# A change to a kernel

A Trainium2 kernel in raw Bass. Each change is traced through the code before it is run; then its result is given, and at the end why.

## The inputs

From the reference program:

~~~python
D_MODEL = 1024
BATCH = 1
SEQ = 512
DEPTH = 2
N_A_LAYERS = DEPTH // 2
N_B_LAYERS = DEPTH - N_A_LAYERS
GDN_HEADS = 8
GDN_DK = 128
GDN_DV = 128
GDN_QK_WIDTH = GDN_HEADS * GDN_DK
GDN_V_WIDTH = GDN_HEADS * GDN_DV
GDN_CONV = 4
GDN_CHUNK = 64
GDN_IN_WIDTH = 2 * GDN_QK_WIDTH + 2 * GDN_V_WIDTH + 2 * GDN_HEADS
FOX_HEADS = 16
FOX_HD = 64
FOX_WIDTH = FOX_HEADS * FOX_HD
FOX_QBLOCK = 128
KV_WIDTH = 2 * FOX_WIDTH + FOX_HEADS
D_FF = int(math.ceil(8 * D_MODEL / 3 / 256) * 256)
RMS_EPS = 1e-6
DEPTH_2 = 1
CHUNK = 64
ROPE_THETA = 10000.0
NEG_INF = -1e30
A_HEADS = 8
A_HEAD_DIM = 64
A_WIDTH = A_HEADS * A_HEAD_DIM
IDX_HEADS = 8
IDX_DIM = 64
IDX_ROPE_DIM = 32
TOPK_MAX = 256
SPARSE_Q_BLOCK = 32
B_HEADS = 8
B_NOPE_DIM = 64
B_ROPE_DIM = 32
B_QK_DIM = B_NOPE_DIM + B_ROPE_DIM
B_V_DIM = 64
B_WIDTH = B_HEADS * B_V_DIM
Q_LORA = 384
KV_LORA = 256
DENSE_Q_BLOCK = 128
D_MIX = A_WIDTH + B_WIDTH
_drawn_inputs = setup_inputs
def setup_inputs(seed=0):
    out = dict(first_inputs(seed))
    for name, value in second_inputs(seed + 1).items():
        if name != "x":
            out[name + "_2"] = value
    return out
def setup_inputs(seed=0):
    import zlib
    import numpy as np
    out = dict(_drawn_inputs(seed))
    spreads = {}
    factors = {'norm_gain_2': 8.0,
     'a_q_norm_2': 8.0,
     'a_k_norm_2': 8.0,
     'b_q_latent_norm_2': 8.0,
     'b_kv_latent_norm_2': 8.0,
     'w_uq_2': 2.952,
     'b_q_norm_2': 8.0,
     'b_k_norm_2': 8.0}
    for name, (base, spread) in spreads.items():
        noise = np.random.default_rng([zlib.crc32(name.encode()), seed]).standard_normal(out[name].shape)
        drawn = base * np.exp(spread * noise) if base else spread * noise
        out[name] = __import__('jax').numpy.asarray(drawn.astype(out[name].dtype))
    for name, factor in factors.items():
        out[name] = (out[name] * factor).astype(out[name].dtype)
    return out
~~~

## The kernel

This version passes the check below. Parts that the changes do not touch are left out, as marked.

~~~python
import math
from contextlib import ExitStack
import numpy as np
import concourse.bass as bass
from concourse import mybir
F32 = mybir.dt.float32
F32R = mybir.dt.float32r
ALU = mybir.AluOpType
ACT = mybir.ActivationFunctionType
AX_X = mybir.AxisListType.X
P = 128
D = 1024
SEQ = 512
TT = SEQ // P
KT = D // P
# ... lines 16 to 18 left out
DFF = int(math.ceil(8 * D / 3 / 256) * 256)
FT = DFF // P
# ... lines 21 to 23 left out
BQ = BN + BR
# ... lines 25 to 29 left out
STAGES = [("qkv", 12), ("z", 4), ("gout", 4), ("fin0", FT), ("fout0", FT // 2), ("fk", 4), ("fv", 4),
          ("fq", 4), ("fo", 4), ("fin1", FT), ("fout1", FT // 2), ("in2", 8), ("uq", 2), ("ukv", 1),
# ... lines 32 to 46 left out
KB = 1024
# ... lines 48 to 54 left out
AT_ARENA = 132 * KB
def program(nc, x_in, wpack, wba, wf, gains, convw, vecs, consts, masks, out):
    ctx = ExitStack()
    with ctx:
# ... lines 59 to 62 left out
        def sem(name):
            if name not in sems:
                sems[name] = ctx.enter_context(nc.semaphore(name))
            return sems[name]
# ... lines 67 to 77 left out
        PS = ctx.enter_context(nc.psum_tensor("PS", [P, 8, 512], F32))
# ... lines 79 to 89 left out
        w_hi, w_lo, w_used = sem("w_hi"), sem("w_lo"), sem("w_used")
        w_loaded = [sem("w_loaded0"), sem("w_loaded1")]
        def act_split(n, static=None, i=0):
            q = n if static is None else static
            act = nc.scalar
            act.wait_ge(w_loaded[q % 2], 16 * (q // 2 + 1) + 16 * i)
            if q >= 2:
                act.wait_ge(w_used, q - 1 + 2 * i)
# ... lines 98 to 109 left out
        class Norm:
            def __init__(self, turn, nth, nth_stat, g, x_ready, same=None):
                self.x0, self.s0, self.p0 = TT * nth, TT * nth_stat, 2 * TT * turn
# ... lines 113 to 115 left out
                self.T = Turn(turn, lambda t, k: xn[t % 2][:, k * P:(k + 1) * P],
# ... lines 117 to 123 left out
            def dve_xn(self, t):
# ... lines 125 to 134 left out
                if t >= 2:
                    v.wait_ge(sem("turn_ps"), self.p0 + 2 * (t - 1))
# ... lines 137 to 150 left out
            def act(self):
                for t in range(TT + 1):
                    if t < TT and self.same is None:
                        self.act_sq(t)
                        self.act_rt(t)
                    if t:
                        self.T.act_tile(t - 1)
            def dve(self):
                for t in range(TT + 1):
                    if t < TT:
                        self.dve_xn(t)
                    if t:
                        self.T.dve(t - 1)
            def pe_head(self, n, before=None, between=None):
                t, T = nc.tensor, self.T
                for c in range(0, TT, 2):
                    T.pe_tile(c, before)
                    T.pe_tile(c + 1, before)
                    T.tile_done(t, c + 1)
                    for m in range(2):
                        t.wait_ge(w_lo, n + m + 1)
                        feat_tile(n + m, c)
                    if between and c == 0:
                        between()
        class Turn:
            def __init__(self, nth, src, ready):
                self.n0, self.src, self.ready = 2 * TT * nth, src, ready
            def pe_tile(self, t, before=None):
                self.ready(nc.tensor, t)
                if before:
                    before(nc.tensor, t)
                for half in range(2):
                    for k in range(4):
                        last = nc.tensor.transpose(PS[:, 2 * t + half, k * P:(k + 1) * P],
                                                   self.src(t, 4 * half + k), ident)
                    last.then_inc(sem("turn_ps"), 1)
            def pe(self):
                for t in range(TT):
                    self.pe_tile(t)
            def act_tile(self, t):
                for half in range(2):
                    nc.scalar.wait_ge(sem("turn_ps"), self.n0 + 2 * t + half + 1)
                    nc.scalar.activation(hT_hi[:, 4 * half:4 * half + 4, t * P:(t + 1) * P],
                                         PS[:, 2 * t + half, :].rearrange("p (k c) -> p k c", k=4),
                                         ACT.Copy).then_inc(sem("turn_hi"), 1)
            def act(self):
                for t in range(TT):
                    self.act_tile(t)
            def dve(self, t):
                for half in range(2):
                    nc.vector.wait_ge(sem("turn_hi"), self.n0 + 2 * t + half + 1)
                    o = (slice(None), slice(4 * half, 4 * half + 4), slice(t * P, (t + 1) * P))
                    nc.vector.tensor_tensor(hT_lo[o], PS[:, 2 * t + half, :].rearrange("p (k c) -> p k c", k=4),
                                            hT_hi[o].bitcast(F32), ALU.subtract).then_inc(sem("turn_lo"), 1)
            def tile_done(self, eng, t):
                eng.wait_ge(sem("turn_lo"), self.n0 + 2 * t + 2)
            def done(self, eng):
                eng.wait_ge(sem("turn_lo"), self.n0 + 2 * TT)
        def gain_ready(eng, g):
            eng.wait_ge(sem(f"gain{g % 2}_in"), 16 * (g // 2 + 1))
        def gain_load(g, free):
            if free is not None:
                free(nc.sync)
            nc.sync.dma_start(gain[g % 2][:, :], gains[g:g + 1, :].partition_broadcast(P)).then_inc(sem(f"gain{g % 2}_in"), 16)
        class Mix:
            def __init__(self, nth, stage, nslots, g):
                self.n0, self.m0 = TT * nth, (TT - 1) * nth
                self.b, self.ns, self.g = BASE[stage], nslots, g
                self.ss, self.ms, self.rt, self.r = (stat(TT) for _ in range(4))
            def mix_ready(self, eng, t):
                if t < TT - 1:
# ... lines 222 to 230 stand in the diff
                        a, b = first and kk == 0, final and kk == 1
                        for half in range(2):
                            nc.tensor.matmul(PS[:, 2 * t + half, :], lhi(kk, t), whi[q][:, kk * D + half * 512:][:, 0:512],
                                             start=a, stop=False)
                        for half in range(2):
                            nc.tensor.matmul(PS[:, 2 * t + half, :], lhi(kk, t), wlo[q][:, kk * D + half * 512:][:, 0:512],
                                             start=False, stop=False)
                        for half in range(2):
                            last = nc.tensor.matmul(PS[:, 2 * t + half, :], llo(kk, t),
# ... lines 240 to 246 stand in the diff
            def act_rt(self, t):
                nc.scalar.wait_ge(sem("mix_ms"), self.n0 + t + 1)
                nc.scalar.activation(self.rt[:, t:t + 1], self.ms[:, t:t + 1], ACT.Sqrt).then_inc(sem("mix_rt"), 1)
            def dve_x(self, t):
                v = nc.vector
                v.wait_ge(sem("mix_ss"), self.n0 + t + 1)
                v.tensor_scalar(self.ms[:, t:t + 1], self.ss[:, t:t + 1], 1.0 / D, EPS, ALU.mult,
                                ALU.add).then_inc(sem("mix_ms"), 1)
                v.wait_ge(sem("mix_rt"), self.n0 + t + 1)
                v.reciprocal(self.r[:, t:t + 1], self.rt[:, t:t + 1]).then_inc(dve_step, 1)
                stepped()
                if t == 0:
                    gain_ready(v, self.g)
                v.scalar_tensor_tensor(out=mixed[:, :].rearrange("p (a b) -> p a b", a=2),
                                       in0=PS[:, 2 * t:2 * t + 2, :], scalar=self.r[:, t:t + 1],
                                       in1=gain[self.g % 2][:, :].rearrange("p (a b) -> p a b", a=2), op0=ALU.mult,
                                       op1=ALU.mult).then_inc(dve_step, 1)
                stepped()
                v.tensor_tensor(x_sb[:, t, :], x_sb[:, t, :], mixed[:, :], ALU.add).then_inc(sem("mix_x"), 1)
                v.wait_ge(sem("mix_x"), self.n0 + t + 1)
            def x_ready(self, eng, t):
                eng.wait_ge(sem("mix_x"), self.n0 + t + 1)
        CHAIN = ["M0", "N0", "M1", "N1", "S", "T0", "T1", "M2", "M3", "N2", "N3", "T2", "T3"]
        def act_chain(mix, norm, split):
            for kind, *t in CHAIN:
                if kind == "S":
                    act_split(split)
                elif kind == "T":
                    norm.T.act_tile(int(t[0]))
                else:
                    m = mix if kind == "M" else norm
                    m.act_sq(int(t[0]))
                    m.act_rt(int(t[0]))
        def dve_chain(mix, norm):
            step = {"M": mix.dve_x, "N": norm.dve_xn, "T": norm.T.dve}
            for kind, *t in CHAIN:
                if kind != "S":
                    step[kind](int(t[0]))
        def x_loaded(eng, t):
            eng.wait_ge(sem(f"x_in{t}"), 16)
        N0 = Norm(0, 0, 0, 0, x_loaded)
        GOUT = Mix(0, "gout", 4, 1)
        NF0 = Norm(2, 1, 1, 2, GOUT.x_ready)
        FOUT0 = Mix(1, "fout0", FT // 2, 3)
        NKV = Norm(3, 2, 2, 4, FOUT0.x_ready)
        NQ = Norm(4, 3, 0, 5, FOUT0.x_ready, NKV)
        FO = Mix(2, "fo", 4, 6)
        NF1 = Norm(6, 4, 3, 7, FO.x_ready)
        FOUT1 = Mix(3, "fout1", FT // 2, 8)
        N2 = Norm(7, 5, 4, 9, FOUT1.x_ready)
        def feat_slot(q, wait_slot, rhs=None):
            for h in range(2):
                for k in range(KT):
                    w = (slice(None), slice(k * 256 + h * P, k * 256 + (h + 1) * P))
                    o = PS[:, 2 * q + h, :]
                    nc.tensor.matmul(o, whi[q][w], hT_hi[:, k, :], start=(k == 0), stop=False)
                    nc.tensor.matmul(o, whi[q][w], hT_lo[:, k, :], start=False, stop=False)
                    last = nc.tensor.matmul(o, wlo[q][w], hT_hi[:, k, :], start=False, stop=(k == KT - 1))
            last.then_inc(w_used, 1)
        def feat_tile(n, t):
            q, ts = n % 2, slice(t * P, (t + 2) * P)
            for h in range(2):
                for k in range(KT):
                    w = (slice(None), slice(k * 256 + h * P, k * 256 + (h + 1) * P))
                    o = PS[:, 2 * q + h, ts]
                    nc.tensor.matmul(o, whi[q][w], hT_hi[:, k, ts], start=(k == 0), stop=False)
                    nc.tensor.matmul(o, whi[q][w], hT_lo[:, k, ts], start=False, stop=False)
                    last = nc.tensor.matmul(o, wlo[q][w], hT_hi[:, k, ts], start=False, stop=(k == KT - 1))
            if t == TT - 2:
                last.then_inc(w_used, 1)
        def tok_slot(n, k0, nk, cols, bank0, first, final, hi=None, lo=None, tiles=range(TT)):
            hi, lo = hi or hT_hi, lo or hT_lo
            q = n % 2
            for t in tiles:
                for kk in range(nk):
                    w = (slice(None), slice(kk * cols, (kk + 1) * cols))
                    ts = slice(t * P, (t + 1) * P)
                    o = PS[:, bank0 + t, 0:cols]
                    nc.tensor.matmul(o, hi[:, k0 + kk, ts], whi[q][w], start=(first and kk == 0), stop=False)
                    nc.tensor.matmul(o, hi[:, k0 + kk, ts], wlo[q][w], start=False, stop=False)
                    last = nc.tensor.matmul(o, lo[:, k0 + kk, ts], whi[q][w], start=False,
                                            stop=(final and kk == nk - 1))
            if tiles[-1] == TT - 1:
                last.then_inc(w_used, 1)
# ... lines 331 to 346 left out
        def act_qkv_step(i, first):
            for p in range(2):
                nc.scalar.wait_ge(w_used, BASE["qkv"] + p + 1 + 2 * i)
                for h in range(2):
                    if not first:
# ... lines 352 to 359 left out
        def dve_qkv_step(i, first):
            v = nc.vector
            for p in range(2):
                for h in range(2):
                    j = 4 * i + 2 * p + h
                    v.wait_ge(sem("qkv_raw"), j + 1)
                    if not (first and p == 0):
# ... lines 367 to 376 left out
        def small_product(which, bank, done):
            nc.tensor.wait_ge(sem("ws_lo"), 1)
            o = PS[0:16, bank, :]
            for k in range(KT):
# ... lines 381 to 383 left out
                last = nc.tensor.matmul(o, wslo[w], hT_hi[:, k, :], start=False, stop=(k == KT - 1))
            last.then_inc(sem(done), 1)
        def turn_logits(bank, nth):
            nc.tensor.wait_ge(sem("logitT"), nth)
            for t in range(TT):
                last = nc.tensor.transpose(PS[:, bank, t * 16:(t + 1) * 16], logitT[:, t * P:(t + 1) * P], ident[0:16, 0:16])
            last.then_inc(sem("logits"), 1)
        sqb = [b[:, 0:SEQ] for b in cva] + [b[:, 0:SEQ] for b in cvb]
        def pe_sums(j0, j1):
            for j in range(j0, j1):
                nc.tensor.wait_ge(sem("qk_sq"), j + 1)
                for c in range(TT):
                    last = nc.tensor.matmul(PS[:, 6, c * 16 + j:c * 16 + j + 1], sqb[j % 6][:, c * P:(c + 1) * P],
                                            ones[:, 0:1], start=True, stop=True)
                last.then_inc(sem("qk_ss"), 1)
        def pe_z():
# ... lines 400 to 409 left out
            for c in range(TT):
                tok_slot(b + 3, 4, 4, 512, 0, False, True, tiles=[c])
# ... lines 412 to 421 left out
        def act_z():
            b, a = BASE["z"], nc.scalar
            act_split(b + 2)
            a.wait_ge(w_used, b + 2)
# ... lines 426 to 441 left out
            a.wait_ge(w_used, b + 4)
# ... lines 443 to 524 left out
        def group(name, b, hf, lhsT, rhs, transpose=False):
            for j in range(4):
                h = 4 * hf + j
                o = PS[:, b + hf, j * P:(j + 1) * P]
                if transpose:
                    last = nc.tensor.transpose(o, lhsT(h), ident)
                else:
                    last = nc.tensor.matmul(o, lhsT(h), rhs(h), start=True, stop=True)
            last.then_inc(sem("g_" + name), 1)
# ... lines 534 to 701 left out
                        v.tensor_tensor(B["X"][:, hs(hf), :], B["X"][:, hs(hf), :], bank(2 + hf),
                                        ALU.subtract).then_inc(sem("g_X"), 1)
                    gl(v, "XTm", c, l, hf)
                    v.tensor_tensor(B["XT"][:, hs(hf), :], B["XT"][:, hs(hf), :], bank(4 + hf),
                                    ALU.subtract).then_inc(sem("g_XT"), 1)
                for hf in range(2):
                    if l < LEVELS:
                        gx(v, "X", c, l, hf)
                    gl(v, "XT", c, l, hf)
            for hf in range(2):
                if c:
                    g1(v, "KS", c, hf)
                    v.tensor_tensor(B["r"][:, hs(hf), :], bank(6 + hf), bt(beG[:, c, hs(hf)], HB),
                                    ALU.mult).then_inc(sem("g_ks"), 1)
                    g1(v, "ks", c, hf)
                    v.tensor_tensor(B["r"][:, hs(hf), :], B["bv"][:, hs(hf), :], B["r"][:, hs(hf), :],
                                    ALU.subtract).then_inc(sem("g_r"), 1)
            for hf in range(2):
                if c:
                    g1(v, "QS", c, hf)
                    v.tensor_tensor(B["A"][:, hs(hf), :], bank(2 + hf), bt(rqeG[:, c, hs(hf)], HB),
                                    ALU.mult).then_inc(sem("g_oq"), 1)
                gw(v, "O2", c, hf)
                v.tensor_tensor(B["Aqk"][:, hs(hf), :], bank(4 + hf), bt(rqs[:, c, hs(hf)], HB),
                                ALU.mult).then_inc(sem("g_o2"), 1)
                gw(v, "o2", c, hf)
                if c:
                    g1(v, "oq", c, hf)
                    v.tensor_tensor(B["Aqk"][:, hs(hf), :], B["Aqk"][:, hs(hf), :], B["A"][:, hs(hf), :],
                                    ALU.add).then_inc(sem("g_o"), 1)
            if c < TT - 1:
                for hf in range(2):
                    gw(v, "SU", c, hf)
                    if c:
                        v.tensor_tensor(B["S"][:, hs(hf), :], B["S"][:, hs(hf), :], bt(eL[:, c, hs(hf)], HB),
                                        ALU.mult).then_inc(dve_step, 1)
                        stepped()
                        v.tensor_tensor(B["S"][:, hs(hf), :], B["S"][:, hs(hf), :], bank(6 + hf),
                                        ALU.add).then_inc(sem("g_S"), 1)
                    else:
                        v.tensor_copy(B["S"][:, hs(hf), :], bank(6 + hf)).then_inc(sem("g_S"), 1)
            v.wait_ge(sem("g_osq"), c + 1)
            v.tensor_reduce(oss[:, :], B["A"][:, :, :], AX_X, ALU.add).then_inc(dve_step, 1)
            stepped()
            v.tensor_scalar(oms[:, :], oss[:, :], 1.0 / GD, EPS, ALU.mult, ALU.add).then_inc(sem("g_oms"), 1)
            v.wait_ge(sem("g_ort"), c + 1)
            v.reciprocal(orr[:, :], ort[:, :]).then_inc(dve_step, 1)
            stepped()
            v.tensor_tensor(B["Aqk"][:, :, :], B["Aqk"][:, :, :], bt(orr[:, :], [P, GH, P]),
                            ALU.mult).then_inc(dve_step, 1)
            stepped()
            v.wait_ge(sem("g_gz"), c + 1)
            zc = zs[:, c, :].rearrange("p (h d) -> p h d", h=GH)
            v.tensor_tensor(zc, zc, B["Aqk"][:, :, :], ALU.mult).then_inc(sem("g_og"), 1)
        GT = Turn(1, lambda t, k: zs[:, t, k * P:(k + 1) * P], lambda eng, t: eng.wait_ge(sem("g_og"), TT))
        act_sb = at("act_sb", AT_ARENA, [P, FT, SEQ])
        ahi = [at(f"ahi{i}", AT_ARENA + 44 * KB + 4 * KB * i, [P, 2, SEQ], F32R) for i in range(2)]
        alo = [at(f"alo{i}", AT_ARENA + 52 * KB + 4 * KB * i, [P, 2, SEQ], F32R) for i in range(2)]
        sil = [at(f"sil{i}", AT_ARENA + 60 * KB + 2 * KB * i, [P, SEQ]) for i in range(2)]
        NP = FT // 2
        class Ffn:
            def __init__(self, l, norm, mix, after):
                self.norm, self.mix, self.next = norm, mix, after
                self.b, self.c = BASE[f"fin{l}"], BASE[f"fout{l}"]
                self.p0, self.h0 = FT * l, NP * l
            def pe(self):
                t = nc.tensor
                self.norm.pe_head(self.b)
                def step(i):
                    for p in range(2):
                        t.wait_ge(w_lo, self.b + p + 1 + 2 * i)
                        t.wait_ge(sem("ffn_prod"), self.p0 + 2 * i + p - 1)
# ... lines 774 to 796 stand in the diff
                a = nc.scalar
                def step(i, first, cut=False):
                    for p in range(2):
                        a.wait_ge(w_used, self.b + p + 1 + 2 * i)
                        if not first:
                            a.wait_ge(sem("ffn_prod"), self.p0 + 2 * i + p - 1)
# ... lines 803 to 812 stand in the diff
                        self.hi_of(2 + p, i)
                act_split(self.c + NP - 1)
                self.hi_of(NP - 1)
                act_split(self.c + NP)
                act_chain(self.mix, self.next, self.c + NP + 1)
            def dve(self):
                v = nc.vector
                def step(i):
                    for p in range(2):
# ... lines 822 to 835 stand in the diff
                dve_chain(self.mix, self.next)
        F0 = Ffn(0, NF0, FOUT0, NKV)
        F1 = Ffn(1, NF1, FOUT1, N2)
        class Attention:
            def __init__(self, before, heads, q, k, v, mask, out, pbuf, ptbuf, after=None, ready=None, copies="vector"):
                self.q, self.k, self.v, self.mask, self.out = q, k, v, mask, out
                self.pbuf, self.ptbuf, self.after, self.ready, self.copies = pbuf, ptbuf, after, ready, copies
                self.groups = [(i, b) for i in range(TT - 1, -1, -1) for b in range(heads // 8)]
                self.units = [(g, i, 8 * b + j) for g, (i, b) in enumerate(self.groups) for j in range(8)]
                self.nm, self.rs, self.ri = stat(4), stat(TT * heads), stat(TT * heads)
                self.u0 = sum(len(a.units) for a in before)
                self.g0 = sum(len(a.groups) for a in before)
            def obank(self, g):
                return 4 + (self.g0 + g) % 2
            def ring(self, u):
                n = (self.u0 + u) % 3
                return (0, 1, 6)[n], (2, 3, 7)[n], n
            def pe_scores(self, u):
                t = nc.tensor
                g, i, h = self.units[u]
                if self.u0 + u >= 3:
                    t.wait_ge(sem("at_exp"), self.u0 + u - 2)
                if self.ready and h % 8 == 0 and i:
                    self.ready(i)
                full, m = self.mask(i)
                b, q = self.ring(u)[0], self.q(h, i)
                n, d = (i + 1) * P, i * P
                if full:
                    t.matmul(PS[:, b, 0:n].rearrange("p (j c) -> p j c", c=P), q, self.k(h, 0, i + 1), start=True, stop=False)
                    t.matmul(PS[:, b, 0:n], identr[:, :], m, start=False, stop=True).then_inc(sem("at_score"), 1)
                else:
                    if i:
                        t.matmul(PS[:, b, 0:d].rearrange("p (j c) -> p j c", c=P), q, self.k(h, 0, i), start=True, stop=True)
                    t.matmul(PS[:, b, d:n], q, self.k(h, i, i + 1), start=True, stop=False)
                    t.matmul(PS[:, b, d:n], ident, m, start=False, stop=True).then_inc(sem("at_score"), 1)
            def pe_turn(self, u):
                t = nc.tensor
                _, i, h = self.units[u]
                t.wait_ge(sem("at_exp"), self.u0 + u + 1)
                if self.u0 + u >= 3:
                    t.wait_ge(sem("at_pt"), self.u0 + u - 2)
                _, b, m = self.ring(u)
                for j in range(i + 1):
                    last = t.transpose(PS[:, b, j * P:(j + 1) * P], self.pbuf[m][:, j * P:(j + 1) * P], ident)
                last.then_inc(sem("at_turned"), 1)
            def pe_values(self, u):
                t = nc.tensor
                g, i, h = self.units[u]
                t.wait_ge(sem("at_pt"), self.u0 + u + 1)
                if h % 8 == 0 and self.g0 + g >= 2:
                    t.wait_ge(sem("at_out"), self.g0 + g - 1)
                c = (h % 8) * 64
                for j in range(i + 1):
                    last = t.matmul(PS[:, self.obank(g), c:c + 64], self.ptbuf[self.ring(u)[2]][:, j * P:(j + 1) * P],
                                    self.v(h, j), start=(j == 0), stop=(j == i))
                last.then_inc(sem("at_pv"), 1)
            def pe(self):
                n = len(self.units)
                for u in range(n + 3):
                    if u < n:
                        self.pe_scores(u)
                    if 2 <= u < n + 2:
                        self.pe_turn(u - 2)
                    if u >= 3:
                        self.pe_values(u - 3)
            def exp(self, u):
                a = nc.scalar
                a.wait_ge(sem("at_max"), self.u0 + u + 1)
                if self.u0 + u >= 3:
                    a.wait_ge(sem("at_turned"), self.u0 + u - 2)
                n = (self.units[u][1] + 1) * P
# ... lines 907 to 979 left out
        def act_heads(stage, dst, scale):
            b = BASE[stage]
            for m in range(4):
                nc.scalar.wait_ge(w_used, b + m + 1)
# ... lines 984 to 987 left out
        def dve_heads(stage, dst, scale):
            b = BASE[stage]
            for m in range(4):
                nc.vector.wait_ge(w_used, b + m + 1)
# ... lines 992 to 998 left out
        def pe_foxproj():
            t = nc.tensor
            NKV.pe_head(BASE["fk"])
            pe_heads("fk")
            b = BASE["fv"]
            for cb in range(2):
                if cb:
                    t.wait_ge(sem("heads_a"), 8)
                    t.wait_ge(sem("heads_v"), 8)
                for m in range(2):
                    t.wait_ge(w_lo, b + 2 * cb + m + 1)
                    tok_slot(b + 2 * cb + m, 4 * m, 4, 512, 4 - 4 * cb, m == 0, m == 1)
            t.wait_ge(sem("fv"), 1)
            small_product(1, 4, "f_logits")
            turn_logits(6, 2)
            def sum_gates():
                t.wait_ge(sem("lf"), 1)
                for j in range(TT):
                    last = t.matmul(PS[0:16, 5, j * P:SEQ], lf[:, j, :], const("upto")[:, 0:SEQ - j * P], start=(j == 0),
                                    stop=(j == TT - 1), skip_group_check=True)
                last.then_inc(sem("c_sum"), 1)
            NQ.pe_head(BASE["fq"], foxproj_free, sum_gates)
            pe_heads("fq")
        def act_foxproj():
            a = nc.scalar
            act_heads("fk", KA, 1.0)
            b = BASE["fv"]
            for cb in range(2):
                act_split(b + 2 * cb + 2)
                a.wait_ge(w_used, b + 2 * cb + 2)
                a.activation(FV[:, :, cb * 512:(cb + 1) * 512], PS[:, 4 - 4 * cb:8 - 4 * cb, :],
                             ACT.Copy).then_inc(sem("fv"), 1)
                act_split(b + 2 * cb + 3)
            a.wait_ge(sem("f_logits"), 1)
            a.activation(logitT[:, :], PS[0:16, 4, :], ACT.Copy).then_inc(sem("logitT"), 1)
            a.wait_ge(sem("fna"), 1)
            a.activation(fe[:, :, :], fna[:, :, :], ACT.Exp).then_inc(gate_a, 1)
            a.wait_ge(gate_a, 6)
            a.activation(fln[:, :, :], fe[:, :, :], ACT.Ln, bias=1.0).then_inc(gate_a, 1)
            NQ.T.act_tile(0)
            NQ.T.act_tile(1)
            a.wait_ge(sem("c_sum"), 1)
            a.activation(crow[0][:, :], PS[0:16, 5, :], ACT.Copy).then_inc(sem("c_rows"), 1)
            a.activation(crow[1][:, :], PS[0:16, 5, :], ACT.Copy, scale=-1.0).then_inc(sem("c_rows"), 1)
            NQ.T.act_tile(2)
            NQ.T.act_tile(3)
            act_heads("fq", QA, FD ** -0.5)
        def dve_foxproj():
            v = nc.vector
            dve_heads("fk", KA, 1.0)
            v.memset(KA[64:66, :, :], 1.0).then_inc(sem("rows1"), 1)
            v.memset(QA[64:66, :, :], 1.0).then_inc(sem("rows1"), 1)
            NQ.dve_xn(0)
            NQ.dve_xn(1)
            v.wait_ge(sem("logits"), 2)
            v.tensor_tensor(fl[:, :, :], PS[:, 6, 0:64].rearrange("p (t h) -> p t h", t=TT), rows(bfg, TT),
                            ALU.add).then_inc(dve_step, 1)
            stepped()
            v.tensor_scalar(fm[:, :, :], fl[:, :, :], 0.0, None, ALU.min).then_inc(dve_step, 1)
            stepped()
            v.scalar_tensor_tensor(out=fna[:, :, :], in0=fm[:, :, :], scalar=2.0, in1=fl[:, :, :], op0=ALU.mult,
                                   op1=ALU.subtract).then_inc(sem("fna"), 1)
            v.wait_ge(gate_a, 7)
            v.tensor_tensor(lf[:, :, :], fm[:, :, :], fln[:, :, :], ALU.subtract).then_inc(sem("lf"), 1)
            for t in (0, 1):
                NQ.T.dve(t)
            for t in (2, 3):
                NQ.dve_xn(t)
            for t in (2, 3):
                NQ.T.dve(t)
            dve_heads("fq", QA, FD ** -0.5)
        def pe_fox():
            nc.tensor.wait_ge(sem("heads_a"), 16)
            nc.tensor.wait_ge(sem("heads_v"), 16)
            nc.tensor.wait_ge(sem("crows_in"), 32)
# ... lines 1074 to 1084 stand in the diff
            act_chain(mix, norm, BASE[stage] + 5)
        STEPS = ["cq", "ckv", "qi", "Tcq", "Tckv", "qa", "uq0", "uq1", "ukv0", "ukv1", "ka", "va", "Tqi", "ga", "Tqa",
                 "Tki", "gb", "Tqb0", "Tqb1", "Tkb0", "Tkb1", "Tka"]
        PREPS = ["cq", "ckv", "lcq", "lckv", "qi", "qa", "qb0", "qb1", "kb", "ka"]
        BLK = ["cq", "ckv", "qi", "qa", "ka", "va", "ga", "gb"]
        COLS = {n: c1 - c0 for n, (c0, c1) in zip(BLK, IN2_BLOCKS)}
        SLOT_OF = {n: (BASE["in2"] if j < 4 else BASE["in2b"] - 8) + 2 * j for j, n in enumerate(BLK)}
        HEADS4 = [P, TT, AH, AD]
        qa, ka, qi, va = (at(n, AT_ARENA + 8 * KB * i, [P, TT, AH, AD]) for i, n in enumerate(("qa", "ka", "qi", "va")))
        cqb = at("cqb", AT_ARENA + 24 * KB, [P, TT, COLS["cq"]])
        ckvb = at("ckvb", AT_ARENA + 32 * KB, [P, TT, COLS["ckv"]])
        gz = at("gz", AT_ARENA + 32 * KB, [P, TT, D])
        tmp_a = at("tmp_a", AT_ARENA + 37 * KB, [P, 2048])
        tmp_b = at("tmp_b", AT_XN, [P, 3072])
        vlat = at("vlat", AT_ARENA + 45 * KB, [P, QL + KVL])
        qb = at("qb", AT_ARENA + 48 * KB, [P, TT, BH, P])
        kb = at("kb", AT_ARENA + 64 * KB, [P, TT, BH, P])
        vb = at("vb", AT_ARENA + 80 * KB, [P, TT, BH, BV])
        vh = at("vh", AT_ARENA + 88 * KB, [P, 2 * AD + 2 * BQ])
        krb = at("krb", AT_ARENA + 88 * KB + 1536, [P, TT, BR])
        kir = at("kir", AT_WS, [P, TT, P])
        lat_hi = at("lat_hi", AT_GAIN, [P, 5, SEQ], F32R)
        lat_lo = at("lat_lo", AT_GAIN + 10 * KB, [P, 5, SEQ], F32R)
        pbuf = [at(f"pbuf{i}", AT_HLO + 2 * KB * i, [P, SEQ]) for i in range(3)]
        ptbuf = [at(f"ptbuf{i}", AT_HLO + 6 * KB + 2 * KB * i, [P, SEQ]) for i in range(3)]
        obuf = [at(f"obuf{i}", AT_HLO + 12 * KB + 2 * KB * i, [P, 512]) for i in range(2)]
        score = [at(f"score{i}", AT_GAIN + 2 * KB * i, [P, SEQ]) for i in range(3)]
        topm = [at(f"topm{i}", AT_XN + 2 * KB * i, [P, SEQ], F32R) for i in range(3)]
        wi = stat(TT * AH).rearrange("p (t h) -> p t h", t=TT)
        rms_s, rms_m, rms_t, rms_r = (stat(TT * BH) for _ in range(4))
        top8 = stat(8)
        evacs = {n: (2 if n in ("ukv0", "ukv1") else 1) for n in STEPS}
        def evac_done(eng, name):
            eng.wait_ge(sem("st_evac"), sum(evacs[n] for n in STEPS[:STEPS.index(name) + 1]))
        def prep_done(eng, name):
            eng.wait_ge(sem("prep"), PREPS.index(name) + 1)
        TURNS = [n for n in STEPS if n[0] == "T"]
        def group_of(name):
            return 4 * (STEPS.index(name) % 2)
        def pe_step(name):
            t, g = nc.tensor, group_of(name)
            s = STEPS.index(name)
            if s >= 2:
                evac_done(t, STEPS[s - 2])
                if name == "Tqb0":
                    t.wait_ge(sem("idx_sum"), len(IDX))
                if STEPS[s - 2] in ("Tcq", "Tckv"):
                    prep_done(t, "l" + STEPS[s - 2][1:])
            if name in BLK:
                n = SLOT_OF[name]
                for m in range(2):
                    t.wait_ge(w_lo, n + m + 1)
                    tok_slot(n + m, 4 * m, 4, COLS[name], g, m == 0, m == 1)
            elif name in ("uq0", "uq1"):
                n = BASE["uq"] + int(name[2])
                prep_done(t, "lcq")
                t.wait_ge(w_lo, n + 1)
                tok_slot(n, 0, QL // P, 384, g, True, True, lat_hi, lat_lo)
            elif name in ("ukv0", "ukv1"):
                half, q = int(name[3]), BASE["ukv"] % 2
                prep_done(t, "lckv")
                t.wait_ge(w_lo, BASE["ukv"] + 1)
                for tt in range(TT):
                    for kk in range(2):
                        w = (slice(None), slice(kk * D + 512 * half, kk * D + 512 * half + 512))
                        ts = slice(tt * P, (tt + 1) * P)
                        o = PS[:, g + tt, :]
                        t.matmul(o, lat_hi[:, 3 + kk, ts], whi[q][w], start=(kk == 0), stop=False)
                        t.matmul(o, lat_hi[:, 3 + kk, ts], wlo[q][w], start=False, stop=False)
                        last = t.matmul(o, lat_lo[:, 3 + kk, ts], whi[q][w], start=False, stop=(kk == 1))
                last.then_inc(w_used if half else sem("kv_half"), 1)
            else:
                prep_done(t, {"Tki": "qi"}.get(name, name[1:].rstrip("01") if name[1] == "k" else name[1:]))
                if name in ("Tcq", "Tckv"):
                    src, first, nk = (cqb, 72, 3) if name == "Tcq" else (ckvb, 0, 2)
                    for k in range(nk):
                        for tt in range(TT):
                            last = t.transpose(PS[:, g + k, tt * P:(tt + 1) * P],
                                               src[:, tt, first + k * P:first + (k + 1) * P], ident)
                elif name == "Tki":
                    for tt in range(TT):
                        last = t.transpose(PS[:, g, tt * P:(tt + 1) * P], kir[:, tt, :], ident)
                elif name in ("Tqi", "Tqa", "Tka"):
                    src = {"Tqi": qi, "Tqa": qa, "Tka": ka}[name].rearrange("p t h c -> p t (h c)")
                    for tt in range(TT):
                        for k in range(4):
                            last = t.transpose(PS[:, g + tt, k * P:(k + 1) * P], src[:, tt, k * P:(k + 1) * P], ident)
                else:
                    src, q = {"q": qb, "k": kb}[name[1]], int(name[3])
                    for tt in range(TT):
                        for j in range(4):
                            last = t.transpose(PS[0:BQ, g + tt, j * P:(j + 1) * P], src[:, tt, 4 * q + j, 0:BQ], ident)
                last.then_inc(sem("turned"), 1)
# ... lines 1178 to 1227 left out
        def dve_rms(name, x, tmp, gain_row, last=None):
# ... lines 1229 to 1244 left out
            o.then_inc(sem("prep") if last else dve_step, 1)
            if not last:
                stepped()
        def dve_rope(x, half, table, tmp, last):
# ... lines 1249 to 1262 left out
            v.tensor_tensor(x2, x2, a, ALU.add).then_inc(sem("prep") if last else dve_step, 1)
            stepped(1 if last else 2)
# ... lines 1265 to 1371 left out
        SPA = Attention([FOX, MLA], AH, lambda h, i: qaT[half_of(h)[0], i, half_of(h)[1]],
                        lambda h, a, b: kaT[half_of(h)[0], a:b, half_of(h)[1]],
                        lambda h, j: va[:, j, h, :], mask_a, out_view, pbuf, ptbuf, after=after_out(0), copies="scalar",
                        ready=lambda i: nc.tensor.wait_ge(sem("mask"), 5 - i))
# ... lines 1376 to 1381 left out
        def pe_second():
            n = SLOT_OF["cq"]
            for t in range(TT):
                N2.T.pe_tile(t)
                N2.T.tile_done(nc.tensor, t)
                for m in range(2):
                    nc.tensor.wait_ge(w_lo, n + m + 1)
                    tok_slot(n + m, 4 * m, 4, COLS["cq"], 0, m == 0, m == 1, tiles=[t])
# ... lines 1390 to 1441 left out
        def _(t):
            t.wait_ge(sem("const_in"), 16)
            N0.pe_head(BASE["qkv"])
            with t.Fori(1, 6) as i:
# ... lines 1446 to 1460 left out
        def _(a):
            N0.act_first()
            act_qkv_step(0, True)
            with a.Fori(1, 6) as i:
# ... lines 1465 to 1478 left out
        def _(v):
# ... lines 1480 to 1485 left out
            with v.Fori(1, 6) as i:
# ... lines 1487 to 1501 left out
        def pool_low(n0, n1):
            p = nc.gpsimd
            def low(n, q):
                p.wait_ge(w_hi, n + 1)
                p.tensor_tensor(wlo[q][:, :], wraw[q][:, :], whi[q][:, :].bitcast(F32),
                                ALU.subtract).then_inc(w_lo, 1)
            if n0 % 2:
                low(n0, 1)
                n0 += 1
            if n1 - n0 >= 2:
                with p.Fori(0, (n1 - n0) // 2) as i:
                    low(n0 + 2 * i, 0)
                    low(n0 + 2 * i + 1, 1)
            if (n1 - n0) % 2:
                low(n1 - 1, 0)
# ... lines 1517 to 1526 left out
        def _(s):
            def load(n0, n1):
# ... lines 1529 to 1539 left out
                if n1 - n0 >= 2:
                    with s.Fori(0, (n1 - n0) // 2) as i:
# ... lines 1542 to 1605 left out
def pack(inputs):
# ... lines 1607 to 1613 left out
    def tiles(w, k0, nk, c0, c1):
        return w[k0 * P:(k0 + nk) * P, c0:c1].reshape(nk, P, c1 - c0).transpose(1, 0, 2)
    def by_features(w, c0, c1):
        for c in range(c0, c1, 256):
            add(tiles(w, 0, KT, c, c + 256))
    def by_tokens(w, blocks, nk=4):
        for c0, c1 in blocks:
            for k0 in range(0, KT, nk):
                add(tiles(w, k0, nk, c0, c1))
    def by_rows(w):
        for k0 in range(0, w.shape[0] // P, 2):
            add(tiles(w, k0, 2, 0, D))
# ... lines 1626 to 1629 left out
    for l in range(2):
# ... lines 1631 to 1636 left out
        for j in range(FT):
            g, u = tiles(w, 0, KT, j * P, (j + 1) * P), tiles(w, 0, KT, DFF + j * P, DFF + (j + 1) * P)
# ... lines 1639 to 1641 left out
    for h in range(2):
        add(tiles(n["w_uq_2"][0], 0, QL // P, 384 * h, 384 * (h + 1)))
    add(tiles(n["w_ukv_2"][0], 0, KVL // P, 0, D))
    by_tokens(n["w_in_2"][0], IN2_BLOCKS[4:])
    by_rows(n["w_out_2"][0])
    small = [tiles(w, 0, KT, c, c + 16).reshape(P, -1) for w, c in ((gin, 4096), (kv, 2 * D))]
# ... lines 1648 to 1668 left out
~~~

## The check

Each version is built for the chip and then run in the instruction-level simulator with its race detector on. The run must end, and the outputs must be finite and agree with the reference within bounds. A version can fail by a data race, a semaphore race, a deadlock, NaN or inf, wrong values, a read of memory that it has not written, or a refusal by the build. The simulator fills memory that was never written with NaN and refuses most reads of bytes that still belong to an earlier tile. The race detector takes semaphore waits and drains, with what follows from them, as order. Queue order serves between TensorE's matmuls and transposes, except in the row-tile case below; on another engine it does not order a compute instruction's write after an earlier compute instruction's read, whatever the distance. It also counts as data races, when nothing orders them, two engines on one PSUM bank and 32-partition quadrant, reads included; two matmuls from different row tiles of one tiling mode into one bank and quadrant; and two Pool instructions in which different Q7 cores both read or both write the same 16 partitions, the cores being counted from each operand's start partition. A wait on an engine's compute instruction covers its earlier compute instructions. Most reads of SBUF or PSUM bytes last written under another tensor's name are refused, padding included.

## Change 1, to the kernel above

~~~diff
--- before.py
+++ after.py
@@ -222,9 +222,9 @@
                     eng.wait_ge(sem("mix_sum"), self.m0 + t + 1)
                 else:
                     eng.wait_ge(w_used, self.b + self.ns)
-            def pe_slot(self, n, first, final, lhi, llo, ready=None):
+            def pe_slot(self, n, first, final, lhi, llo, ready=None, tiles=range(TT)):
                 q = n % 2
-                for t in range(TT):
+                for t in tiles:
                     if ready:
                         ready(t)
                     for kk in range(2):
@@ -240,7 +240,11 @@
                                                     whi[q][:, kk * D + half * 512:][:, 0:512], start=False, stop=b)
                     if final and t < TT - 1:
                         last.then_inc(sem("mix_sum"), 1)
-                last.then_inc(w_used, 1)
+                    if t == tiles[-1] and TT - 1 in tiles:
+                        last.then_inc(w_used, 1)
+            def pe_last(self, slot):
+                for m, t in ((0, 0), (0, 1), (1, 0), (0, 2), (1, 1), (0, 3), (1, 2), (1, 3)):
+                    slot(m, [t])
             def act_sq(self, t):
                 self.mix_ready(nc.scalar, t)
                 square(PS[:, 2 * t:2 * t + 2, :], junk[:, :].rearrange("p (a b) -> p a b", a=2), self.ss[:, t:t + 1], "mix_ss")
@@ -774,23 +778,31 @@
                         feat_slot((self.b + p) % 2, None)
                 with t.Fori(1, NP) as i:
                     step(i)
-                def out(m, static, i=0):
+                def out(m, static, i=0, tiles=range(TT)):
                     t.wait_ge(w_lo, self.c + static + 1 + 2 * i)
                     t.wait_ge(sem("ffn_lo"), self.h0 + static + 1 + 2 * i)
                     q = static % 2
                     self.mix.pe_slot(self.c + static, m == 0, m == NP - 1,
                                      lambda kk, tt: ahi[q][:, kk, tt * P:(tt + 1) * P],
-                                     lambda kk, tt: alo[q][:, kk, tt * P:(tt + 1) * P])
-                out(0, 0)
+                                     lambda kk, tt: alo[q][:, kk, tt * P:(tt + 1) * P], free if m == 0 else None,
+                                     tiles)
+                def free(tt):
+                    if tt == 0:
+                        t.wait_ge(sem("ffn_prod"), self.p0 + FT)
+                out(0, 0, tiles=(2, 3, 0, 1))
                 out(1, 1)
-                with t.Fori(1, (NP - 1) // 2) as i:
+                with t.Fori(1, (NP - 3) // 2) as i:
                     out(-1, 0, i)
                     out(-1, 1, i)
-                out(NP - 1, NP - 1)
+                out(-1, NP - 3)
+                self.mix.pe_last(lambda m, tiles: out(NP - 2 + m, NP - 2 + m, 0, tiles))
             def hi_of(self, static, i=0):
                 if static >= 2:
                     nc.scalar.wait_ge(w_used, self.c + static - 1 + 2 * i)
-                nc.scalar.wait_ge(sem("ffn_prod"), self.p0 + FT)
+                if static < 2:
+                    nc.scalar.wait_ge(sem("ffn_prod"), self.p0 + 2 * static + 2)
+                else:
+                    nc.scalar.wait_ge(sem("ffn_prod"), self.p0 + FT)
                 nc.scalar.activation(ahi[static % 2][:, :, :], act_sb[:, bass.ds(2 * static + 4 * i, 2), :],
                                      ACT.Copy).then_inc(sem("ffn_hi"), 1)
             def act(self):
@@ -803,10 +815,12 @@
                         a.activation(sil[p][:, :], PS[:, 2 * ((self.b + p) % 2), :], ACT.Silu).then_inc(sem("ffn_silu"), 1)
                         act_split(None, self.b + p + 2, i)
                 step(0, True)
-                with a.Fori(1, NP) as i:
+                with a.Fori(1, 4) as i:
                     step(i, False)
                 self.hi_of(0)
                 self.hi_of(1)
+                with a.Fori(4, NP) as i:
+                    step(i, False)
                 with a.Fori(0, (NP - 3) // 2) as i:
                     for p in range(2):
                         act_split(None, self.c + 2 + p, i)
@@ -822,14 +836,19 @@
                         v.wait_ge(sem("ffn_silu"), self.p0 + 2 * i + p + 1)
                         v.tensor_tensor(act_sb[:, bass.ds(2 * i + p, 1), :].rearrange("p a b -> p (a b)"), sil[p][:, :],
                                         PS[:, 2 * ((self.b + p) % 2) + 1, :], ALU.mult).then_inc(sem("ffn_prod"), 1)
-                with v.Fori(0, NP) as i:
-                    step(i)
                 def low(static, i=0):
                     v.wait_ge(sem("ffn_hi"), self.h0 + static + 1 + 2 * i)
                     v.tensor_tensor(alo[static % 2][:, :, :], act_sb[:, bass.ds(2 * static + 4 * i, 2), :],
                                     ahi[static % 2][:, :, :].bitcast(F32), ALU.subtract).then_inc(sem("ffn_lo"), 1)
+                with v.Fori(0, 5) as i:
+                    step(i)
+                v.wait_ge(sem("ffn_prod"), self.p0 + 4)
+                low(0)
+                low(1)
+                with v.Fori(5, NP) as i:
+                    step(i)
                 v.wait_ge(sem("ffn_prod"), self.p0 + FT)
-                with v.Fori(0, (NP - 1) // 2) as i:
+                with v.Fori(1, (NP - 1) // 2) as i:
                     low(0, i)
                     low(1, i)
                 low(NP - 1)
@@ -1074,11 +1093,14 @@
             FOX.pe()
             FT_.pe()
         def pe_rows(mix, stage, turn):
-            for m in range(4):
+            def slot(m, tiles):
                 nc.tensor.wait_ge(w_lo, BASE[stage] + m + 1)
                 mix.pe_slot(BASE[stage] + m, m == 0, m == 3, lambda kk, tt: hT_hi[:, 2 * m + kk, tt * P:(tt + 1) * P],
                             lambda kk, tt: hT_lo[:, 2 * m + kk, tt * P:(tt + 1) * P],
-                            (lambda tt: turn.tile_done(nc.tensor, tt)) if m == 0 else None)
+                            (lambda tt: turn.tile_done(nc.tensor, tt)) if m == 0 else None, tiles)
+            slot(0, range(TT))
+            slot(1, range(TT))
+            mix.pe_last(lambda m, tiles: slot(2 + m, tiles))
         def act_rows(mix, stage, norm):
             for m in range(3):
                 act_split(BASE[stage] + m + 2)
~~~

### Trace

1. Hunks in order.
   - `pe_slot` gains `tiles`, and its `w_used` increment moves inside the tile loop. `pe_last` interleaves the last two slots of a Mix (banks 2t, 2t+1; `mix_sum`, `w_used`).
   - `Ffn.pe`: slot 0 runs tiles 2, 3, 0, 1 with a new `free` wait on `ffn_prod`. The loop is shortened and `pe_last` ends it.
   - `hi_of`: slots 0 and 1 wait for fewer products.
   - `Ffn.act`: `hi_of(0)` and `hi_of(1)` move between steps 3 and 4.
   - `Ffn.dve`: `low(0)` and `low(1)` move between steps 4 and 5.
   - `pe_rows`: slots 0 and 1 whole, slots 2 and 3 through `pe_last`.

2. Constants. DFF = ceil(10.67)*256 = 2816, so FT = 22 and NP = 11. For l = 1, `p0` = 22 and `h0` = 11.

3. Is `w_used` raised once per slot? The test is `if t == tiles[-1] and TT - 1 in tiles`.
   - For range(4) it fires at t=3.
   - For (2, 3, 0, 1), tile 3 is in the tuple and the last is 1, so it fires at t=1, the end of the slot.
   - For [0], [1], [2] it never fires; for [3] it fires.
   - In `pe_last` the order is (0,0), (0,1), (1,0), (0,2), (1,1), (0,3), (1,2), (1,3). The first slot counts at (0,3), when all four of its tiles have been issued, and the second at (1,3). The matmuls complete in program order, as the Trainium skill's TensorE page says, so a count of n+1 still means slot n is done.

4. Slot coverage in `Ffn.pe`. `out(0,0)` and `out(1,1)` come first. `Fori(1, (NP - 3) // 2)` is i = 1, 2, 3, giving slots 2 to 7. `out(-1, NP - 3)` is slot 8, and `pe_last` gives 9 and 10. All eleven appear. `final` is m == 10, only in the second of the pair; `first` is m == 0, only slot 0. Parity q = static % 2 gives ahi[1] for slot 9 and ahi[0] for slot 10, while the weight half uses (c+static) % 2. The names fit: `free` is defined before `out` is first called, and `tiles` is passed after `ready`.

5. PSUM in slot 0. Tiles 2 and 3 write banks 4 to 7 with no `ffn_prod` wait. Who else could be on those banks? `feat_slot` and `feat_tile` write banks 2q+h, so 0 to 3; the silu and the product read 0 to 3 as well. Banks 4 to 7 last held transposes of tiles 2 and 3, and `T.tile_done(t, c + 1)` with c = 2 made PE wait for `turn_lo` on tile 3, which follows both the ACT and the DVE read.
   Tile 0 then meets `t.wait_ge(sem("ffn_prod"), self.p0 + FT)`. Products end after their silu, so all readers of banks 0 to 3 are finished. Tile 1 stands after it on the same queue. The wait that formerly came through `ffn_lo` is thus replaced at the right tile.

6. Early `hi_of` on ACT. `hi_of(0)` reads act_sb rows 0, 1 and waits `p0+2`; `hi_of(1)` reads rows 2, 3 and waits `p0+4`. Product 2i+p+1 writes row 2i+p, so the counts match. `hi_of(2+p, i)` for i = 0..3 does slots 2 to 9, then `hi_of(NP - 1)` does 10, each behind all 22 products.
   Bytes: act_sb fills 44 KiB, ahi 44–52, alo 52–60, sil 60–64, so the early writes meet no live FFN buffer. Could an earlier tenant of the arena still be read? Before `hi_of(0)`, ACT has waited `w_used` (covering PE's earlier work) and `ffn_prod` (covering DVE's, and through `ffn_silu` its own earlier ACT instructions). The tenants' own lines are partly left out.

7. Early `low` on DVE. Steps 0–4 give products 1–10. DVE then waits `ffn_prod` ≥ p0+4, which completes its own writes of rows 0–3. `low(0)` waits `ffn_hi` h0+1, `low(1)` h0+2. Then steps 5–10, the FT wait, `Fori(1, 5)` for slots 2–9, and `low(10)`. `ffn_lo` counts stay in slot order, so PE's h0+static+1 means the intended slot.

8. Does the interleave deadlock?
   - ACT at `hi_of(0)` needs products up to 4, which DVE makes in steps 0–1 from silus ACT has issued.
   - DVE at `low(0)` needs step 4's silus first, and ACT passes `hi_of(0)` and `hi_of(1)` before step 4. ACT step 4 waits p0+7 and p0+8, from DVE step 3. ACT step 5 waits p0+9 and p0+10, from DVE step 4. No cycle closes.
   - PE at slot 0 waits for `w_lo` of slot c: ACT split it at i=10, p=0 (b+22 = c). `free` needs only DVE steps, which need no `out`.

9. `pe_last` in the FFN. At (1,0) PE needs slot 10's weights, `ahi[0]` and `alo[0]` before slot 9 has ended. Is any of these tied to slot 9's end?
   - `act_split(self.c + NP - 1)` waits `w_used` ≥ c+9, slot 8 done.
   - `hi_of(10)` waits c+static-1 = c+9, the same.
   - `low(10)` waits `ffn_hi` h0+11.
   - Slot 9's ahi[1], alo[1] and weights sit in the other half.

   So all are supplied. `act_split(c+11)` needs slot 9 done, and comes after `hi_of(10)` on ACT, so it waits only for (0,3). It overwrites slot 9's weight half, which nothing later reads.

10. Reuse of the pairs in the loop. `hi_of(2)` writes ahi[0] after `w_used` c+1. Slot 0 being done means PE had waited `ffn_lo`, so both DVE's read of ahi[0] and PE's reads are finished. `low(2)` writes alo[0] after `ffn_hi` h0+3, hence after the same event. The trip i=3 repeats it with c+7 and c+8.

11. Mix readers. `mix_sum` rises at (1,0), (1,1), (1,2) in tile order, and ACT's `mix_ready` waits m0+t+1; tile 3 waits `w_used` b+ns. After (1,0), PE does not touch banks 0, 1 until the next head's transpose, which sits behind `x_ready`. (0,2) and (0,3) go to banks 4–7, and their readers wait for the final sums. The chain starts after `act_split(c+11)`, so `mixed` and the norm scratch cannot be written before slot 9 has ended; DVE follows through `mix_ss`. Nothing starts under slot 9's reads.

12. `pe_rows`. Each `slot(m, tiles)` binds its own m; `tile_done` applies per tile in slot 0. `pe_last` needs slot 3's split, `act_split(BASE+3)`, which waits `w_used` BASE+2, slot 1 done. `act_split(BASE+4)` waits BASE+3, reached at (0,3), and it is queued after the split of slot 3. No loop of waits arises. Tiles accumulate in separate banks, with `start` only for m=0, so the interleave leaves the sums alone.

13. Weighing. Counts, parities, semaphore values and bank ownership all agree, and no operand changes its legality. The riskiest new access is slot 0 writing banks while products may still be read; tiles 2 and 3 use other banks, and `t.wait_ge(sem("ffn_prod"), self.p0 + FT)` closes tiles 0 and 1. The remaining doubt is the unseen arena tenants under the earlier ahi and alo writes. The forecast is a pass.

Verdict before the run: it passes the check (chance of passing: 90 in 100).

### Result

The version passed the check.

## Why change 1 passed

A near version failed with a data race:

~~~text
PsumBankConflict: PSUM bank conflict (core 0): PE WRITE(PS) and the earlier DVE READ(PS) both use PSUM bank 1, partitions 0-31, and nothing orders them: the earlier instruction is DVE instruction #421 and engine PE is only synchronized with DVE instructions through #420.
Prior Instruction I-10624 : DVE TensorTensor out=[dt.float32@act_sb_94_set:R[DVE_tmp_10629][[11264, 128], [1, 512]]] in=[dt.float32@sil0_99_set:[[512, 128], [1, 512]], dt.float32@PS_set+512:[[4096, 128], [1, 512]]] op=AluOpType.mult  update:S[ffn_prod]++1
[cut]
~~~

From that version to this one:

~~~diff
--- before.py
+++ after.py
@@ -241,5 +241,5 @@
                     if final and t < TT - 1:
                         last.then_inc(sem("mix_sum"), 1)
-                    if t == TT - 1:
+                    if t == tiles[-1] and TT - 1 in tiles:
                         last.then_inc(w_used, 1)
             def pe_last(self, slot):
@@ -785,6 +785,10 @@
                     self.mix.pe_slot(self.c + static, m == 0, m == NP - 1,
                                      lambda kk, tt: ahi[q][:, kk, tt * P:(tt + 1) * P],
-                                     lambda kk, tt: alo[q][:, kk, tt * P:(tt + 1) * P], tiles=tiles)
-                out(0, 0)
+                                     lambda kk, tt: alo[q][:, kk, tt * P:(tt + 1) * P], free if m == 0 else None,
+                                     tiles)
+                def free(tt):
+                    if tt == 0:
+                        t.wait_ge(sem("ffn_prod"), self.p0 + FT)
+                out(0, 0, tiles=(2, 3, 0, 1))
                 out(1, 1)
                 with t.Fori(1, (NP - 3) // 2) as i:
~~~

The place most likely to break is slot 0 of the FFN output product taking banks 0 to 3 while DVE still multiplies out of them. `low(0)` and `low(1)` now stand after `step(0..4)`, so `ffn_lo` covers only the products up to 10. Until this change they followed `v.wait_ge(sem("ffn_prod"), self.p0 + FT)`, so PE's wait on `ffn_lo` implied all 22 products.

PE's last own wait, in step i=10, p=1, is p0+20. Products 21 and 22 read banks 1 and 3 (or 3 and 1, by the parity of `self.b`) and are left uncovered.

The near version has no `free`. Its message fits: a PE write and a DVE `mult` of `sil0` with bank 1 into `act_sb`, with PE synchronized through DVE #420 while the reader is #421. That reader fits product 21: `sil0` makes it p = 0, and PE's own waits end at product 20; the row itself is held in a register.

Here tiles 2 and 3 go first into banks 4 to 7, and tile 0 meets `t.wait_ge(sem("ffn_prod"), self.p0 + FT)`.

The rule, from the message and the Trainium skill's PSUM page: two engines on one bank and quadrant need an order.

On a chip. No chip run of this version is shown, and a pass in the simulator leaves that open.

The trace in hindsight. The forecast was right. Step 5 decided it: it placed the silu and the product on banks 0 to 3, off the banks of tiles 2 and 3, and found the `p0 + FT` wait at tile 0, the line the near version lacks. One slip: step 8 says "ACT at `hi_of(0)` needs products up to 4", but `hi_of(0)` waits for p0+2; p0+4 belongs to `hi_of(1)`. DVE steps 0 and 1 supply both, so its conclusion stands. The other steps' counts hold on recounting. Steps 6 and 11 rest partly on left-out lines, the arena tenants and the Norm's ready wait; the pass settles these doubts for the simulator.

To carry over. When work whose semaphore a consumer waits on is moved ahead of part of the producer loop, check what else that wait used to imply, here the last PSUM reads by DVE, and find the wait that now orders them before the bank is rewritten.
